# Middle phase: PSUM bank placement and tensor-engine ordering of the sample-state value broadcasts among the KV row transposes

A Trainium2 kernel in raw Bass, reviewed for correctness before it was run.

## The reference

~~~python
import jax, jax.numpy as jnp
from jax import lax
import numpy as np
D_MODEL = 1024
BATCH = 1
SEQ = 1024
DEPTH = 1
DEC_BATCH = 8
DEC_SEQ = 1
PAST_LEN = 4096
PAGE_SIZE = 128
GLA_HEADS = 4
GLA_DK = 64
GLA_DV = 128
GLA_GATE_RANK = 16
GLA_GATE_TEMP = 16.0
GLA_CHUNK = 64
NSA_HEADS = 8
NSA_KV_HEADS = 2
NSA_GROUP = NSA_HEADS // NSA_KV_HEADS
NSA_HEAD_DIM = 64
CMP_LEN = 32
CMP_STRIDE = 16
CMP_HIDDEN = 128
SEL_BLOCK = 64
SEL_TOPK = 16
WINDOW = 512
NSA_QBLK = 64
D_FF = 4 * D_MODEL
EPS = 1e-6
NEG_SCORE = -1e9
FORCE_SCORE = 1e9
GLA_QK_W = GLA_HEADS * GLA_DK
GLA_V_W = GLA_HEADS * GLA_DV
NSA_Q_W = NSA_HEADS * NSA_HEAD_DIM
NSA_KV_W = NSA_KV_HEADS * NSA_HEAD_DIM
MIX_WIDTH = GLA_V_W + NSA_Q_W
IN_SIZES = (GLA_QK_W, GLA_QK_W, GLA_V_W, GLA_V_W, GLA_GATE_RANK, NSA_Q_W, 6 * NSA_KV_W, 3 * NSA_HEADS)
IN_WIDTH = 2 * GLA_QK_W + 2 * GLA_V_W + GLA_GATE_RANK + NSA_Q_W + 6 * NSA_KV_W + 3 * NSA_HEADS
kernel_name = 'hymba_gla_nsa_sandwich_decoder_step'
def rms_norm(x, w):
    xf = x.astype(jnp.float32)
    y = xf * lax.rsqrt(jnp.mean(xf * xf, axis=-1, keepdims=True) + EPS)
    return (y * w.astype(jnp.float32)).astype(x.dtype)
def masked_softmax(s, mask):
    s = jnp.where(mask, s.astype(jnp.float32), -1e30)
    m = jnp.max(s, axis=-1, keepdims=True)
    e = jnp.where(mask, jnp.exp(s - m), 0.0)
    return e / jnp.maximum(jnp.sum(e, axis=-1, keepdims=True), 1e-30)
def alibi_slopes():
    h = jnp.arange(1, NSA_HEADS + 1, dtype=jnp.float32)
    return (2.0 ** (-8.0 * h / NSA_HEADS)).reshape(NSA_KV_HEADS, NSA_GROUP)
def project(h, w_in, w_gla_gate, b_gla_gate):
    B, T, _ = h.shape
    z = jnp.einsum('btd,de->bte', h, w_in)
    points, acc = [], 0
    for s in IN_SIZES[:-1]:
        acc += s
        points.append(acc)
    gq, gk, gv, gr, glr, nq, nkv, ng = jnp.split(z, points, axis=-1)
    gla_q = gq.reshape(B, T, GLA_HEADS, GLA_DK) * (GLA_DK ** -0.5)
    gla_k = gk.reshape(B, T, GLA_HEADS, GLA_DK)
    gla_v = gv.reshape(B, T, GLA_HEADS, GLA_DV)
    gla_g = jax.nn.log_sigmoid((glr @ w_gla_gate + b_gla_gate).astype(jnp.float32)).reshape(B, T, GLA_HEADS, GLA_DK) / GLA_GATE_TEMP
    nsa_q = nq.reshape(B, T, NSA_KV_HEADS, NSA_GROUP, NSA_HEAD_DIM).transpose(0, 2, 3, 1, 4)
    nsa_kv = nkv.reshape(B, T, 6, NSA_KV_HEADS, NSA_HEAD_DIM)
    nsa_g = jax.nn.sigmoid(ng.astype(jnp.float32)).reshape(B, T, 3, NSA_KV_HEADS, NSA_GROUP).transpose(2, 0, 3, 4, 1)[..., None]
    return gla_q, gla_k, gla_v, gla_g, gr, nsa_q, nsa_kv, nsa_g
def gla_chunked(q, k, v, g, s0):
    B, T, H, _ = q.shape
    DV = v.shape[-1]
    C = min(GLA_CHUNK, T)
    NC = T // C
    def to_chunks(a):
        return a.astype(jnp.float32).reshape(B, NC, C, H, a.shape[-1]).transpose(1, 0, 3, 2, 4)
    causal = jnp.tril(jnp.ones((C, C), dtype=bool))
    def step(S, inp):
        qc, kc, vc, gc = inp
        b = jnp.cumsum(gc, axis=2)
        qe = qc * jnp.exp(b)
        a = jnp.where(causal, jnp.einsum('bhik,bhjk->bhij', qe, kc * jnp.exp(-b)), 0.0)
        o = jnp.einsum('bhij,bhjv->bhiv', a, vc) + jnp.einsum('bhik,bhkv->bhiv', qe, S)
        b_last = b[:, :, -1:, :]
        S = jnp.exp(b_last[:, :, 0, :, None]) * S + jnp.einsum('bhjk,bhjv->bhkv', kc * jnp.exp(b_last - b), vc)
        return S, o
    S, o = lax.scan(step, s0.astype(jnp.float32), (to_chunks(q), to_chunks(k), to_chunks(v), to_chunks(g)))
    return o.transpose(1, 0, 3, 2, 4).reshape(B, T, H, DV), S
def gla_recurrent(q, k, v, g, s0):
    def step(S, inp):
        qt, kt, vt, gt = inp
        S = jnp.exp(gt)[..., None] * S + kt[..., None] * vt[..., None, :]
        return S, jnp.einsum('bhk,bhkv->bhv', qt, S)
    seq = lambda a: a.astype(jnp.float32).transpose(1, 0, 2, 3)
    S, o = lax.scan(step, s0.astype(jnp.float32), (seq(q), seq(k), seq(v), seq(g)))
    return o.transpose(1, 0, 2, 3), S
def gla_output(o, r, gain):
    B, T = o.shape[:2]
    o = o * lax.rsqrt(jnp.mean(o * o, axis=-1, keepdims=True) + EPS) * gain.astype(jnp.float32)
    return (o.reshape(B, T, GLA_V_W) * jax.nn.silu(r.astype(jnp.float32))).astype(r.dtype)
def compress(rows, w1, pe, w2):
    B, L, Hk, Dh = rows.shape
    x = rows.transpose(0, 2, 1, 3).reshape(B * Hk, L, Dh)
    hid = lax.conv_general_dilated(x, w1.astype(x.dtype), (CMP_STRIDE,), 'VALID', dimension_numbers=('NWC', 'WIO', 'NWC'))
    hid = hid + jnp.einsum('jd,jdf->f', pe, w1).astype(hid.dtype)
    out = jax.nn.gelu(hid) @ w2
    return out.reshape(B, Hk, out.shape[1], Dh)
def cmp_attend(qg, q_pos, kc, vc, slopes):
    n = kc.shape[2]
    end = jnp.arange(n) * CMP_STRIDE + CMP_LEN - 1
    dist = (q_pos[:, None] - end[None, :]).astype(jnp.float32)
    s = jnp.einsum('bhgtd,bhnd->bhgtn', qg, kc).astype(jnp.float32) * (NSA_HEAD_DIM ** -0.5) - slopes[None, :, :, None, None] * dist
    p = masked_softmax(s, dist >= 0)
    return jnp.einsum('bhgtn,bhnd->bhgtd', p.astype(vc.dtype), vc), p
def select_blocks(p_cmp, q_pos, L):
    n_cmp = p_cmp.shape[-1]
    n_sel = -(-L // SEL_BLOCK)
    cs = jnp.arange(n_cmp) * CMP_STRIDE
    ss = jnp.arange(n_sel) * SEL_BLOCK
    overlap = ((cs[:, None] < ss[None, :] + SEL_BLOCK) & (cs[:, None] + CMP_LEN > ss[None, :])).astype(jnp.float32)
    imp = jnp.einsum('bhgtn,ns->bhts', p_cmp, overlap)
    cur = (q_pos // SEL_BLOCK)[:, None]
    j = jnp.arange(n_sel)[None, :]
    valid = j <= cur
    forced = (j == 0) | (j == cur) | (j == cur - 1)
    score = jnp.where(valid, jnp.where(forced, FORCE_SCORE, imp), NEG_SCORE)
    vals, idx = lax.top_k(score, min(SEL_TOPK, n_sel))
    return idx, vals > 0.5 * NEG_SCORE
def to_blocks(rows):
    B, L, Hk, Dh = rows.shape
    n_sel = -(-L // SEL_BLOCK)
    rows = jnp.pad(rows, ((0, 0), (0, n_sel * SEL_BLOCK - L), (0, 0), (0, 0)))
    return rows.reshape(B, n_sel, SEL_BLOCK, Hk, Dh).transpose(0, 3, 1, 2, 4)
def sel_attend(qg, q_pos, idx, ok, kb, vb, slopes):
    gather = jax.vmap(jax.vmap(lambda blocks, ix: blocks[ix]))
    kg = gather(kb, idx)
    vg = gather(vb, idx)
    pos = idx[..., None] * SEL_BLOCK + jnp.arange(SEL_BLOCK)
    dist = (q_pos[:, None, None] - pos).astype(jnp.float32)
    mask = ok[..., None] & (dist >= 0)
    s = jnp.einsum('bhgtd,bhtksd->bhgtks', qg, kg).astype(jnp.float32) * (NSA_HEAD_DIM ** -0.5) - slopes[None, :, :, None, None, None] * dist[:, :, None]
    B, Hk, G, Tq, K, SB = s.shape
    p = masked_softmax(s.reshape(B, Hk, G, Tq, K * SB), mask[:, :, None].reshape(B, Hk, 1, Tq, K * SB)).reshape(s.shape)
    return jnp.einsum('bhgtks,bhtksd->bhgtd', p.astype(vg.dtype), vg)
def win_attend(qg, q_pos, k, v, k_pos, slopes):
    dist = (q_pos[:, None] - k_pos[None, :]).astype(jnp.float32)
    mask = (k_pos[None, :] >= 0) & (dist >= 0) & (dist <= WINDOW)
    s = jnp.einsum('bhgtd,bshd->bhgts', qg, k).astype(jnp.float32) * (NSA_HEAD_DIM ** -0.5) - slopes[None, :, :, None, None] * dist
    p = masked_softmax(s, mask)
    return jnp.einsum('bhgts,bshd->bhgtd', p.astype(v.dtype), v)
def nsa_merge(g, o_cmp, o_slc, o_win, dtype):
    o = g[0] * o_cmp + g[1] * o_slc + g[2] * o_win
    B, Hk, G, T, Dh = o.shape
    return o.transpose(0, 3, 1, 2, 4).reshape(B, T, NSA_Q_W).astype(dtype)
def nsa_prompt(qg, kv, gates, cmp_k, cmp_v, slopes):
    B, Hk, G, T, Dh = qg.shape
    pos = jnp.arange(T)
    kc = compress(kv[:, :, 0], *cmp_k)
    vc = compress(kv[:, :, 1], *cmp_v)
    o_cmp, p_cmp = cmp_attend(qg, pos, kc, vc, slopes)
    idx, ok = select_blocks(p_cmp, pos, T)
    kb = to_blocks(kv[:, :, 2])
    vb = to_blocks(kv[:, :, 3])
    pad = ((0, 0), (WINDOW, 0), (0, 0), (0, 0))
    kw = jnp.pad(kv[:, :, 4], pad)
    vw = jnp.pad(kv[:, :, 5], pad)
    qb = min(NSA_QBLK, T)
    nqb = T // qb
    band = WINDOW + qb
    def blockify(a, axis):
        shape = a.shape[:axis] + (nqb, qb) + a.shape[axis + 1:]
        return jnp.moveaxis(a.reshape(shape), axis, 0)
    def one_block(args):
        n, q_blk, idx_blk, ok_blk = args
        start = n * qb
        q_pos = start + jnp.arange(qb)
        o_s = sel_attend(q_blk, q_pos, idx_blk, ok_blk, kb, vb, slopes)
        k_pos = start - WINDOW + jnp.arange(band)
        o_w = win_attend(q_blk, q_pos, lax.dynamic_slice_in_dim(kw, start, band, axis=1),
                         lax.dynamic_slice_in_dim(vw, start, band, axis=1), k_pos, slopes)
        return o_s, o_w
    o_slc, o_win = lax.map(one_block, (jnp.arange(nqb), blockify(qg, 3), blockify(idx, 2), blockify(ok, 2)))
    unblock = lambda a: jnp.moveaxis(a, 0, 3).reshape(B, Hk, G, T, Dh)
    return nsa_merge(gates, o_cmp, unblock(o_slc), unblock(o_win), qg.dtype)
def nsa_sample(qg, kv_new, gates, past, win_buf, cmp_k, cmp_v, slopes):
    B, Hk, G, Tn, Dh = qg.shape
    P = past.shape[1]
    Wb = win_buf.shape[1]
    pos = P + jnp.arange(Tn)
    rows = jnp.concatenate([past, kv_new[:, :, :4].astype(past.dtype)], axis=1)
    kc = compress(rows[:, :, 0], *cmp_k)
    vc = compress(rows[:, :, 1], *cmp_v)
    o_cmp, p_cmp = cmp_attend(qg, pos, kc, vc, slopes)
    idx, ok = select_blocks(p_cmp, pos, P + Tn)
    o_slc = sel_attend(qg, pos, idx, ok, to_blocks(rows[:, :, 2]), to_blocks(rows[:, :, 3]), slopes)
    wrows = jnp.concatenate([win_buf, kv_new[:, :, 4:].astype(win_buf.dtype)], axis=1)
    k_pos = P - Wb + jnp.arange(Wb + Tn)
    o_win = win_attend(qg, pos, wrows[:, :, 0], wrows[:, :, 1], k_pos, slopes)
    return nsa_merge(gates, o_cmp, o_slc, o_win, qg.dtype), wrows[:, -Wb:]
def finish(x, y_gla, y_nsa, w_out, norm_mix_post, norm_ffn_pre, norm_ffn_post, w_ff_up, w_ff_down):
    y = jnp.concatenate([y_gla, y_nsa], axis=-1) @ w_out
    x = x + rms_norm(y, norm_mix_post)
    h = rms_norm(x, norm_ffn_pre)
    u = jnp.square(jax.nn.relu(h @ w_ff_up))
    return x + rms_norm(u @ w_ff_down, norm_ffn_post)
def setup_inputs(seed: int = 0) -> dict:
    key = jax.random.key(seed)
    ks = jax.random.split(key, 24)
    n_pages = PAST_LEN // PAGE_SIZE
    used = DEC_BATCH * n_pages
    n_pool = used + max(1, used // 4)
    win_rows = min(WINDOW, PAST_LEN)
    f32 = jnp.float32
    nrm = lambda k, shape, scale: jax.random.normal(k, shape, f32) * scale
    gain = lambda k, n: 1.0 + 0.05 * jax.random.normal(k, (DEPTH, n), f32)
    page_table = jax.random.permutation(ks[5], n_pool)[:used].reshape(DEC_BATCH, n_pages).astype(jnp.int32)
    return {
        'x_prompt': nrm(ks[0], (BATCH, SEQ, D_MODEL), 1.0),
        'x_sample': nrm(ks[1], (DEC_BATCH, DEC_SEQ, D_MODEL), 1.0),
        'cache_nsa_kv': nrm(ks[2], (DEPTH, n_pool, PAGE_SIZE, 4, NSA_KV_HEADS, NSA_HEAD_DIM), 1.0),
        'state_nsa_win': nrm(ks[3], (DEPTH, DEC_BATCH, win_rows, 2, NSA_KV_HEADS, NSA_HEAD_DIM), 1.0),
        'state_gla': nrm(ks[4], (DEPTH, DEC_BATCH, GLA_HEADS, GLA_DK, GLA_DV), 0.5),
        'page_table': page_table,
        'norm_mix_pre': gain(ks[6], D_MODEL),
        'norm_mix_post': gain(ks[7], D_MODEL),
        'w_in': nrm(ks[8], (DEPTH, D_MODEL, IN_WIDTH), D_MODEL ** -0.5),
        'w_gla_gate': nrm(ks[9], (DEPTH, GLA_GATE_RANK, GLA_QK_W), GLA_GATE_RANK ** -0.5),
        'b_gla_gate': nrm(ks[10], (DEPTH, GLA_QK_W), 0.1),
        'gla_norm': gain(ks[11], GLA_DV),
        'w_cmpk_1': nrm(ks[12], (DEPTH, CMP_LEN, NSA_HEAD_DIM, CMP_HIDDEN), (CMP_LEN * NSA_HEAD_DIM) ** -0.5),
        'pe_cmpk': nrm(ks[13], (DEPTH, CMP_LEN, NSA_HEAD_DIM), 0.1),
        'w_cmpk_2': nrm(ks[14], (DEPTH, CMP_HIDDEN, NSA_HEAD_DIM), CMP_HIDDEN ** -0.5),
        'w_cmpv_1': nrm(ks[15], (DEPTH, CMP_LEN, NSA_HEAD_DIM, CMP_HIDDEN), (CMP_LEN * NSA_HEAD_DIM) ** -0.5),
        'pe_cmpv': nrm(ks[16], (DEPTH, CMP_LEN, NSA_HEAD_DIM), 0.1),
        'w_cmpv_2': nrm(ks[17], (DEPTH, CMP_HIDDEN, NSA_HEAD_DIM), CMP_HIDDEN ** -0.5),
        'w_out': nrm(ks[18], (DEPTH, MIX_WIDTH, D_MODEL), MIX_WIDTH ** -0.5),
        'norm_ffn_pre': gain(ks[19], D_MODEL),
        'norm_ffn_post': gain(ks[20], D_MODEL),
        'w_ff_up': nrm(ks[21], (DEPTH, D_MODEL, D_FF), D_MODEL ** -0.5),
        'w_ff_down': nrm(ks[22], (DEPTH, D_FF, D_MODEL), D_FF ** -0.5),
    }
def reference(x_prompt, x_sample, cache_nsa_kv, state_nsa_win, state_gla, page_table,
              norm_mix_pre, norm_mix_post, w_in, w_gla_gate, b_gla_gate, gla_norm,
              w_cmpk_1, pe_cmpk, w_cmpk_2, w_cmpv_1, pe_cmpv, w_cmpv_2, w_out,
              norm_ffn_pre, norm_ffn_post, w_ff_up, w_ff_down):
    slopes = alibi_slopes()
    xp, xs = x_prompt, x_sample
    Bp, T, _ = xp.shape
    Bs = xs.shape[0]
    n_pages = page_table.shape[1]
    page = cache_nsa_kv.shape[2]
    kv_p, kv_s, win_p, win_s, gla_p, gla_s = [], [], [], [], [], []
    for l in range(DEPTH):
        cmp_k = (w_cmpk_1[l], pe_cmpk[l], w_cmpk_2[l])
        cmp_v = (w_cmpv_1[l], pe_cmpv[l], w_cmpv_2[l])
        tail = (w_out[l], norm_mix_post[l], norm_ffn_pre[l], norm_ffn_post[l], w_ff_up[l], w_ff_down[l])
        h = rms_norm(xp, norm_mix_pre[l])
        gq, gk, gv, gg, gr, nq, nkv, ng = project(h, w_in[l], w_gla_gate[l], b_gla_gate[l])
        o, S = gla_chunked(gq, gk, gv, gg, jnp.zeros((Bp, GLA_HEADS, GLA_DK, GLA_DV), jnp.float32))
        y_nsa = nsa_prompt(nq, nkv, ng, cmp_k, cmp_v, slopes)
        xp = finish(xp, gla_output(o, gr, gla_norm[l]), y_nsa, *tail)
        kv_p.append(nkv[:, :, :4])
        win_p.append(nkv[:, -min(WINDOW, T):, 4:])
        gla_p.append(S)
        h = rms_norm(xs, norm_mix_pre[l])
        gq, gk, gv, gg, gr, nq, nkv, ng = project(h, w_in[l], w_gla_gate[l], b_gla_gate[l])
        o, S = gla_recurrent(gq, gk, gv, gg, state_gla[l])
        past = cache_nsa_kv[l][page_table].reshape(Bs, n_pages * page, 4, NSA_KV_HEADS, NSA_HEAD_DIM)
        y_nsa, new_win = nsa_sample(nq, nkv, ng, past, state_nsa_win[l], cmp_k, cmp_v, slopes)
        xs = finish(xs, gla_output(o, gr, gla_norm[l]), y_nsa, *tail)
        kv_s.append(nkv[:, :, :4])
        win_s.append(new_win)
        gla_s.append(S)
    return (xp, xs, jnp.stack(kv_p), jnp.stack(kv_s), jnp.stack(win_p), jnp.stack(win_s), jnp.stack(gla_p), jnp.stack(gla_s))
_drawn_inputs = setup_inputs
def setup_inputs(seed=0):
    import zlib
    import numpy as np
    out = dict(_drawn_inputs(seed))
    spreads = {}
    factors = {'pe_cmpk': 8.0}
    for name, (base, spread) in spreads.items():
        noise = np.random.default_rng([zlib.crc32(name.encode()), seed]).standard_normal(out[name].shape)
        drawn = base * np.exp(spread * noise) if base else spread * noise
        out[name] = __import__('jax').numpy.asarray(drawn.astype(out[name].dtype))
    for name, factor in factors.items():
        out[name] = (out[name] * factor).astype(out[name].dtype)
    return out
~~~

## The kernel before

This version failed with a data race:

~~~text
PsumBankConflict: PSUM bank conflict (core 0): DVE READ(PS) and the earlier PE WRITE(PS) both use PSUM bank 3, partitions 0-31, and nothing orders them: the earlier instruction is PE instruction #761 and engine DVE is only synchronized with PE instructions through #760. Two engines may not access one 2048-byte PSUM bank within the same 32-partition quadrant at the same time, reads included and whether or not their bytes overlap (here partitions 0-63 on PE and 0-127 on DVE): the bank is one single-ported RAM per partition and the hardware does not arbitrate. On trn2 the NEFF runs to completion and NRT reports TRAINIUM_NC_ERROR_TYPE_PSUM_COLLISION (NRT_EXEC_COMPLETED_WITH_ERR, code 1004), a colliding read can return corrupted data and a colliding Activation or DVE write is mostly dropped; measured for every pairing of a PE write, an Activation read or write and a DVE read or write in one block, clean across quadrants and across banks. Order the two with a semaphore wait, or put them on different banks. (neuron-cc's scheduler fences such pairs, in a pass concourse does not run; Tile serializes the accesses to each PSUM bank.)
Prior Instruction I-1641 :  PE Matmult wait:S[dg_ready]>=8 out=[dt.float32@PS_set+1792:[[4096, 64], [1, 256]]] in=[dt.float32@Z_set+24248:[[24768, 128], [256, 2], [1, 128]], dt.float32@ones_set:[[128, 128], [1, 64]]] start_tensor_calc=True stop_tensor_calc=True tile_size=(128, 64) tile_position=(0, 0) 
[cut]
~~~

Parts that the change does not touch are left out, as marked.

~~~python
from contextlib import ExitStack
import concourse.bass as bass
from concourse import mybir
FP32 = mybir.dt.float32
INT32 = mybir.dt.int32
ALU = mybir.AluOpType
ACT = mybir.ActivationFunctionType
AX = mybir.AxisListType
ds = bass.ds
D = 1024
T = 1024
B = 8
N = T + B
P = 128
KD = D // P
CH = N // 3
PAST = 4096
PAGE = 128
NPAGES = PAST // PAGE
WIN = 512
GH, DK, DV = 4, 64, 128
CHUNK = 64
H, KVH, HD = 8, 2, 64
G = H // KVH
CLEN, CSTR, CHID = 32, 16, 128
SELB = 64
TOPK = 16
DFF = 4096
EPS = 1e-6
MASKED = -1e30
FLOOR = -1e20
QT = T // P
C_GQ, C_GK, C_GV, C_GR = 0, 256, 512, 1024
C_GLR, C_NQ, C_KV, C_NG = 1536, 1552, 2064, 2832
RANK = 16
NGATE = 3 * H
Z_GQ, Z_GK, Z_GV, Z_GR, Z_Q, Z_KV, Z_SM = 0, 2, 4, 8, 12, 16, 22
NCP = (T - CLEN) // CSTR + 1
NCS = (PAST + 1 - CLEN) // CSTR + 1
NSELS = PAST // SELB + 1
RSEL, RWIN, RCMP = 1024, 640, 119
# ... lines 42 to 58 left out
def layout(nc, ctx, M):
    def sb(name, shape, dt=FP32):
        return ctx.enter_context(nc.sbuf_tensor(name, shape, dt))
# ... lines 62 to 87 left out
    M.PS = ctx.enter_context(nc.psum_tensor("PS", [P, 8, 512], FP32))
    M.sems = {}
    def sem(name):
        if name not in M.sems:
            M.sems[name] = ctx.enter_context(nc.semaphore(name))
# ... lines 93 to 136 left out
HN = N // 2
CW = HN // 2
KQ = 4
M1, M2, M6, M5, M7, M3, M4 = range(7)
SPREAD = (M1, M6, M5, M4)
ADDED = (M2, M7, M3)
# ... lines 143 to 227 left out
def phase_norms(nc, M, A, O, use, front, back):
    NT = QT + 1
    LAG, PLAG = (0, 0) if front is None else (2, 3)
# ... lines 231 to 368 left out
def phase_project(nc, M, A):
    NP = 11
# ... lines 371 to 446 left out
def sample_constants(M):
    K = M.K = Mem()
# ... lines 449 to 464 left out
def phase_mid(nc, M, A, O):
    G4 = H // KVH
    S, HT2 = M.sem, T // 2
    K = sample_constants(M)
    Xf = M.X[:, :, :].rearrange("p a n -> p (a n)")
    G = Xf[:, 0:2 * N].rearrange("p (a n) -> p a n", a=2)
# ... lines 471 to 495 left out
    RS, RW, RC = M.srow[:, 0:RSEL], M.srow[:, RSEL:RSEL + RWIN], M.srow[:, RSEL + RWIN:RSEL + RWIN + RCMP]
    sig = [M.Z[:, Z_KV + s, :] for s in range(2)]
    EXP = ACT.Exp
    DS, OB, X, VT, KT = 0, 2, 4, 6, 7
# ... lines 500 to 507 left out
    orr, oev = S("o_ready"), S("o_moved")
    st_l, egr, dgr, vb, stg, stn, qsr = (S(x) for x in ("state_loaded", "eg_ready", "dg_ready", "vb_ready", "state_decayed",
                                                        "state_new", "qs_ready"))
    so, soe, glas, x2_r, sgm, t1r = S("so_ready"), S("so_moved"), S("gla_stored"), S("cmp_x"), S("r_sigmoid"), S("r_gated")
# ... lines 512 to 525 left out
    with nc.Block() as block:
        @block.sync
        def _(sp):
# ... lines 529 to 548 left out
            for b2 in range(2):
                for c in range(4):
                    sp.dma_start(K.grow[32 * c + 8 * b2:32 * c + 8 * b2 + 8, :, :], M.sg[:, 1:3, b2::2],
                                 allow_slow_non_contiguous=True).then_inc(growl, 16)
                sp.dma_start(K.gcm[8 * b2:8 * b2 + 8, :], M.sg[:, 0, b2::2], allow_slow_non_contiguous=True)\
                  .then_inc(growl, 16)
            sp.wait_ge(stn, B)
            sp.dma_start(O["gla_sample"][0].rearrange("b (a q) k v -> (q k) b a v", q=2), state).then_inc(glas, 16)
            sp.wait_ge(str_, 2 * QT)
            sp.dma_start(O["gla_prompt"][0, 0].rearrange("(a q) k v -> (q k) a v", q=2), Sr[:, 2 * QT % 5]).then_inc(glas, 16)
            sp.wait_ge(growl, 16 * 10)
            sp.wait_ge(stored[0], 16 * 8)
            sp.wait_ge(stored[1], 16 * 6)
            sp.wait_ge(glas, 32)
        @block.gpsimd
        def _(pool):
            pool.tensor_copy(M.zs[:, :, :], M.Z[:, 0:22, T:N]).then_inc(zsr, 1)
            pool.memset(cut, 1.0).then_inc(consts, 1)
            pool.memset(tri, 1.0).then_inc(consts, 1)
            pool.wait_ge(consts, 2)
            pool.memset(cut[:, 0:HT2:CHUNK], 0.0).then_inc(consts, 1)
            pool.affine_select(out=tri, in_=tri, compare_op=ALU.is_ge, fill=0.0, base=0,
                               pattern=[[1, P]], channel_multiplier=-1).then_inc(consts, 1)
            pool.wait_ge(consts, 4)
            pool.affine_select(out=tri[:, CHUNK:P], in_=tri[:, CHUNK:P], compare_op=ALU.is_ge, fill=0.0,
                               base=-CHUNK, pattern=[[0, CHUNK]], channel_multiplier=1).then_inc(consts, 1)
            pool.wait_ge(zsr, 1)
            for b in range(B):
                if b >= 1:
                    pool.wait_ge(vb, b)
                pool.tensor_tensor(dg, M.ident[:, :].rearrange("p (a n) -> p a n", a=1).to_broadcast([P, GH, P]),
                                   M.zs[:, Z_GV:Z_GV + 4, b:b + 1].to_broadcast([P, GH, P]), ALU.mult).then_inc(dgr, 1)
            pool.wait_ge(st_l, 16)
            pool.wait_ge(egr, 1)
            pool.tensor_tensor(state.rearrange("p b a v -> p (b a) v"), state.rearrange("p b a v -> p (b a) v"),
                               eg.rearrange("p b a -> p (b a)").rearrange("p (x y) -> p x y", y=1)
                               .to_broadcast([P, 2 * B, DV]), ALU.mult).then_inc(stg, 1)
            for t in range(QT):
                s = t % 2
                pool.wait_ge(*by(t))
                pool.wait_ge(turned, 7 * t + 7)
                pool.tensor_copy(M.Z[:, Z_KV + 3, cols(t)], st[:, s, 384:512])
                pool.tensor_copy(M.Z[:, Z_KV + 5, cols(t)], st[:, s, 640:768]).then_inc(vcop, 1)
            for h in range(H):
                pool.memset(M.slope[:, h // G4, h % G4:h % G4 + 1], 2.0 ** (-8.0 * (h + 1) / H)).then_inc(slr, 1)
            for r, pat, base, cm in ((K.post, [[1, 4], [4, 4], [16, 32]], 0, 0), (K.biasw, [[1, P]], 0, 0),
                                     (K.cmpb, [[CSTR, NCS]], CLEN - 1 - PAST, 0), (K.offrow, [[1, 4], [0, 4], [4, 8]], 0, 0),
                                     (K.xrow, [[1, 32]], 0, 0), (K.pcol, [[0, 1]], 0, 1)):
                pool.iota(r, pattern=pat, base=base, channel_multiplier=cm,
                          allow_small_or_imprecise_dtypes=True).then_inc(sconst, 1)
            pool.memset(K.gsum, 1.0).then_inc(sconst, 1)
            g4 = K.gsum.rearrange("p (g x) -> p g x", x=G4)
            pool.wait_ge(sconst, 7)
            pool.affine_select(out=g4, in_=g4, compare_op=ALU.is_ge, fill=0.0, base=0,
                               pattern=[[-G4, 4], [0, G4]], channel_multiplier=1).then_inc(sconst, 1)
            pool.wait_ge(sconst, 8)
            pool.affine_select(out=g4, in_=g4, compare_op=ALU.is_ge, fill=0.0, base=G4 - 1,
                               pattern=[[G4, 4], [0, G4]], channel_multiplier=-1).then_inc(sconst, 1)
            pool.wait_ge(orr, QT)
            pool.wait_ge(stored[0], 16 * 8)
            pool.wait_ge(stored[1], 16 * 6)
            for r, pat, base in ((RS, [[1, RSEL]], -(T - P)), (RW, [[1, RWIN]], -WIN),
                                 (RC, [[CSTR, RCMP]], CLEN - 1 - (T - P))):
                pool.iota(r, pattern=pat, base=base, channel_multiplier=-1,
                          allow_small_or_imprecise_dtypes=True).then_inc(tm, 1)
            pool.wait_ge(tm, 3)
            for r, pat, base in ((RS, [[-1, RSEL]], T - P), (RW, [[-1, RWIN]], WIN),
                                 (RC, [[-CSTR, RCMP]], T - P - (CLEN - 1))):
                pool.affine_select(out=r, in_=r, compare_op=ALU.is_ge, fill=MASKED, base=base, pattern=pat,
                                   channel_multiplier=1).then_inc(tm, 1)
            pool.wait_ge(tm, 6)
            pool.affine_select(out=RW, in_=RW, compare_op=ALU.is_ge, fill=MASKED, base=0, pattern=[[1, RWIN]],
                               channel_multiplier=-1).then_inc(tm, 1)
        @block.tensor
        def _(pe):
            def kv_rows(t):
                n, b0 = (P if t < QT else B), kv_bank(t)
                if t == 1:
                    pe.wait_ge(absd, 2)
                    pe.wait_ge(mind, 2)
                if t >= 2:
                    pe.wait_ge(*by(t - 2))
                for j in range(6):
                    nc.tensor.transpose(M.PS[0:n, b0 + j // 4, (j % 4) * P:(j % 4 + 1) * P],
                                        M.Z[:, Z_KV + j, t * P:t * P + n], M.ident[:, :]).then_inc(turned, 1)
                if t < QT:
                    nc.tensor.transpose(M.PS[:, b0 + 1, 256:256 + 40], M.Z[0:40, Z_SM, t * P:t * P + n],
                                        M.ident[0:40, 0:40]).then_inc(turned, 1)
            def new_values(b):
                pe.wait_ge(dgr, b + 1)
                for q in range(2):
                    last = nc.tensor.matmul(M.PS[q * DK:(q + 1) * DK, b // 2, b % 2 * 256:b % 2 * 256 + 256],
                                            M.ones[:, 0:DK], dg[:, q:4:2, :], start=True, stop=True)
                last.then_inc(vb, 1)
            def turn(t):
                if t >= 1:
                    pe.wait_ge(vke, t)
                else:
                    pe.wait_ge(*by(QT))
                pe.wait_ge(qkr, 2 * (t // 4) + 2)
                for h in range(GH):
                    nc.tensor.transpose(M.PS[:, VT, h * P:(h + 1) * P], M.Z[:, Z_GV + h, cols(t)], M.ident[:, :])
                for a in range(2):
                    last = nc.tensor.transpose(M.PS[:, KT, a * P:(a + 1) * P], E3[:, a, cols(t)], M.ident[:, :])
                last.then_inc(vtd, 1)
            def scores(t):
                if t >= 1:
                    pe.wait_ge(amr, t)
                else:
                    pe.wait_ge(*by(QT - 1))
                pe.wait_ge(qkr, 2 * (t // 4) + 1)
                for a in range(2):
                    for q in range(2):
                        r = slice(q * DK, (q + 1) * DK)
                        last = nc.tensor.matmul(M.PS[:, X + q, a * P:(a + 1) * P], E2[r, a, cols(t)],
                                                M.Z[r, Z_GQ + a, cols(t)], start=True, stop=True)
                last.then_inc(ar, 1)
            def increments(t):
                pe.wait_ge(vke, t + 1)
                if t >= 1:
                    pe.wait_ge(str_, 2 * t)
                else:
                    pe.wait_ge(stn, B)
                for c in range(2):
                    for a in range(2):
                        for q in range(2):
                            last = nc.tensor.matmul(M.PS[q * DK:(q + 1) * DK, DS + c, a * P:(a + 1) * P],
                                                    kltk[c * CHUNK:(c + 1) * CHUNK, t % 2, a, q * DK:(q + 1) * DK],
                                                    vtk[c * CHUNK:(c + 1) * CHUNK, t % 2, 2 * a + q, :],
                                                    start=True, stop=True)
                last.then_inc(dsr, 1)
            def outputs(t):
                pe.wait_ge(amr, t + 1)
                if t >= 1:
                    pe.wait_ge(oev, t)
                for a in range(2):
                    for q in range(2):
                        nc.tensor.matmul(M.PS[:, OB + q, a * P:(a + 1) * P], vtk[:, t % 2, 2 * a + q, :],
                                         Am[:, t % 2, q, a, :], start=(a == 0), stop=False, skip_group_check=True)
                pe.wait_ge(str_, 2 * t + 1)
                for c in range(2):
                    for a in range(2):
                        for q in range(2):
                            r = slice(q * DK, (q + 1) * DK)
                            last = nc.tensor.matmul(M.PS[:, OB + q, a * P + c * CHUNK:a * P + (c + 1) * CHUNK],
                                                    Sr[r, (2 * t + c) % 5, a, :],
                                                    M.Z[r, Z_GQ + a, t * P + c * CHUNK:t * P + (c + 1) * CHUNK],
                                                    start=False, stop=True, skip_group_check=True)
                last.then_inc(orr, 1)
            def squares(h):
                pe.wait_ge(sq, h + 1)
                if h >= 2:
                    pe.wait_ge(rt, h - 1)
                for c in range(3):
                    last = nc.tensor.matmul(M.PS[:, 3 * (h % 2) + c, 0:CH], M.ones[:, :],
                                            M.Z[:, h, c * CH:(c + 1) * CH], start=True, stop=True)
                last.then_inc(ss, 1)
            def compress_bias():
                pe.wait_ge(w_l, 96)
                pe.wait_ge(vke, QT)
                for v in range(2):
                    for j in range(16):
                        last = nc.tensor.matmul(M.PS[:, 6, 500 + v:501 + v], w1[:, v, j, :], M.pe[:, v, j:j + 1],
                                                start=(j == 0), stop=(j == 15))
                last.then_inc(conv, 1)
            def compress(v):
                pe.wait_ge(x2_r, v + 1)
                if v == 0:
                    pe.wait_ge(hbr, 1)
                for j in range(16):
                    last = nc.tensor.matmul(M.PS[:, 6 + v, 0:2 * NCP], w1[:, v, j, :],
                                            x2[:, v, :, j % 8, j // 8:j // 8 + NCP], start=(j == 0), stop=(j == 15))
                last.then_inc(conv, 1)
            for a in range(2):
                for c in range(3):
                    last = nc.tensor.matmul(M.PS[:, 3 * a + c, 0:CH], M.wg[:, a * P:(a + 1) * P],
                                            M.Z[0:RANK, Z_SM, c * CH:(c + 1) * CH], start=True, stop=True)
                last.then_inc(xg, 1)
            kv_rows(0)
            kv_rows(1)
            for b in range(4):
                new_values(b)
            kv_rows(2)
            kv_rows(3)
            for b in range(4, B):
                new_values(b)
            for t in range(4, QT + 1):
                kv_rows(t)
            turn(0)
            scores(0)
            increments(0)
            turn(1)
            for t in range(QT):
                if t + 1 < QT:
                    scores(t + 1)
                    increments(t + 1)
                if t + 2 < QT:
                    turn(t + 2)
                outputs(t)
            pe.wait_ge(oev, QT)
            for b in range(B):
                for a in range(2):
                    for q in range(2):
                        r = slice(q * DK, (q + 1) * DK)
                        last = nc.tensor.matmul(M.PS[:, OB + q, a * B + b:a * B + b + 1], state[r, b, a, :],
                                                qs[r, a, b:b + 1], start=True, stop=True)
            last.then_inc(so, 1)
            compress_bias()
            compress(0)
            squares(0)
            squares(1)
            compress(1)
            squares(2)
            squares(3)
            pe.wait_ge(hidr, 2)
            for h in range(2):
                nc.tensor.matmul(M.PS[h * HD:(h + 1) * HD, 6, 0:NCP], M.w2[:, 0, :], hid[:, 0, h, :],
                                 start=True, stop=True)
            for h in range(2):
                last = nc.tensor.matmul(M.PS[0:NCP, 7, h * HD:(h + 1) * HD], hid[:, 1, h, :], M.w2[:, 1, :],
                                        start=True, stop=True)
            last.then_inc(kv_r, 1)
        @block.scalar
        def _(act):
            def kv_rows(t):
                n, b0, s = (P if t < QT else B), kv_bank(t), t % 2
                act.wait_ge(turned, 7 * t + (7 if t < QT else 6))
                if t < QT:
                    nc.scalar.activation(M.gt[:, t, :], M.PS[:, b0 + 1, 256 + RANK:256 + 40], EXP,
                                         scale=-1.0).then_inc(expd, 1)
                if s == 0:
                    if t >= 2:
                        act.wait_ge(stored[s], 16 * stores_of_slot(t - 2))
                        act.wait_ge(vcop, t - 1)
                    nc.scalar.activation(st[0:n, s, 0:512], M.PS[0:n, b0, :], ACT.Copy)
                    nc.scalar.activation(st[0:n, s, 512:768], M.PS[0:n, b0 + 1, 0:256], ACT.Copy).then_inc(rows[0], 1)
            def decays(h):
                act.wait_ge(dlr, h + 1)
                nc.scalar.activation(E2[:, :, half(h)], G[:, :, half(h)], EXP, scale=-1 / 16).then_inc(exr, 1)
                nc.scalar.activation(E3[:, :, half(h)], E3[:, :, half(h)], EXP, scale=1 / 16).then_inc(exr, 1)
                act.wait_ge(exr, 3 * h + 1)
                nc.scalar.activation(G[:, :, half(h)], G[:, :, half(h)], EXP, scale=1 / 16).then_inc(exr, 1)
            def vk(t):
                act.wait_ge(vtd, t + 1)
                if t >= 2:
                    act.wait_ge(orr, t - 1)
                nc.scalar.activation(vtk[:, t % 2], M.PS[:, VT, :].rearrange("p (a n) -> p a n", n=P), ACT.Copy)
                nc.scalar.activation(kltk[:, t % 2], M.PS[:, KT, 0:256].rearrange("p (a n) -> p a n", n=P), ACT.Copy)\
                  .then_inc(vke, 1)
            def out(t):
                act.wait_ge(orr, t + 1)
                for q in range(2):
                    last = nc.scalar.activation(M.hT[:, q:4:2, cols(t)],
                                                M.PS[:, OB + q, 0:256].rearrange("p (a n) -> p a n", n=P), ACT.Copy)
                last.then_inc(oev, 1)
            def sigmoid(h):
                if h < 2:
                    act.wait_ge(x2_r, h + 1)
                    act.wait_ge(turned, 7 * QT + 6)
                else:
                    act.wait_ge(t1r, h - 1)
                nc.scalar.activation(sig[h % 2], M.Z[:, Z_GR + h, :], ACT.Sigmoid).then_inc(sgm, 1)
            act.dma_start(O["win_sample"][0, :, 0:WIN - 1].rearrange("b r c k d -> b (r c k d)"),
                          A["state_nsa_win"][0, :, 1:WIN].rearrange("b r c k d -> b (r c k d)")).then_inc(wmove, 16)
            for br in range(3):
                act.dma_start(M.sg[:, br, :], M.Z[RANK + br * H:RANK + (br + 1) * H, Z_SM, T:N]).then_inc(sgl, 16)
            for a in range(2):
                act.wait_ge(xg, a + 1)
                if a == 1:
                    act.wait_ge(mind, 1)
                nc.scalar.activation(soft[a].rearrange("p (c n) -> p c n", n=CH), M.PS[:, 3 * a:3 * a + 3, 0:CH],
                                     ACT.Abs, bias=M.bg[:, a:a + 1]).then_inc(absd, 1)
            act.wait_ge(absd, 2)
            for a in range(2):
                nc.scalar.activation(soft[a], soft[a], EXP, scale=-1.0).then_inc(soft_r, 1)
            act.wait_ge(soft_r, 2)
            for a in range(2):
                nc.scalar.activation(soft[a], soft[a], ACT.Ln, bias=M.one[:, 0:1]).then_inc(soft_r, 1)
            kv_rows(0)
            kv_rows(1)
            act.wait_ge(g_ready, 2)
            nc.scalar.activation(eg.rearrange("p b a -> p a b"), G[:, :, T:N], EXP, scale=1 / 16).then_inc(egr, 1)
            kv_rows(2)
            decays(0)
            for t in range(3, QT + 1):
                kv_rows(t)
            act.wait_ge(sgl, 48)
            nc.scalar.activation(M.sg[:, :, :], M.sg[:, :, :], EXP, scale=-1.0).then_inc(sgate, 1)
# ... lines 837 to 842 left out
                if t >= 4:
                    sigmoid(t - 4)
                out(t)
            act.wait_ge(so, 1)
            for q in range(2):
                nc.scalar.activation(M.hT[:, q:4:2, T:N], M.PS[:, OB + q, 0:16].rearrange("p (a b) -> p a b", b=B),
                                     ACT.Copy).then_inc(soe, 1)
            act.wait_ge(soe, 2)
            act.wait_ge(oev, QT)
            for h in range(GH):
                nc.scalar.activation(M.Z[:, h, :], M.hT[:, h, :], ACT.Square).then_inc(sq, 1)
            act.wait_ge(conv, 1)
            nc.scalar.activation(M.hb, M.PS[:, 6, 500:502], ACT.Copy).then_inc(hbr, 1)
            act.wait_ge(hbr, 1)
            for v in range(2):
                act.wait_ge(conv, v + 2)
                nc.scalar.activation(hid[:, v, :, :].rearrange("p h n -> p (h n)"), M.PS[:, 6 + v, 0:2 * NCP],
                                     ACT.Gelu_apprx_tanh, bias=M.hb[:, v:v + 1]).then_inc(hidr, 1)
            for h in range(GH):
                act.wait_ge(ss, h + 1)
                nc.scalar.activation(M.Z[:, h, :].rearrange("p (c n) -> p c n", n=CH),
                                     M.PS[:, 3 * (h % 2):3 * (h % 2) + 3, 0:CH], ACT.Ln,
                                     bias=M.eps[:, 0:1], scale=1.0 / DV).then_inc(rt, 1)
            for h in range(GH):
                act.wait_ge(rt, h + 1)
                nc.scalar.activation(M.Z[:, h, :], M.Z[:, h, :], EXP, scale=-0.5).then_inc(rs, 1)
            act.wait_ge(kv_r, 1)
            nc.scalar.activation(M.kcT, M.PS[:, 6, 0:NCP], ACT.Copy)
            nc.scalar.activation(M.vcp[0:NCP, :], M.PS[0:NCP, 7, 0:P], ACT.Copy)
            act.wait_ge(wmove, 16)
        @block.vector
        def _(dve):
            ch = Chain(dve, step)
            def kv_rows(t):
                b0, s = kv_bank(t), t % 2
                dve.wait_ge(turned, 7 * t + 7)
                if t >= 2:
                    dve.wait_ge(stored[s], 16 * stores_of_slot(t - 2))
                    dve.wait_ge(vcop, t - 1)
                nc.vector.tensor_copy(st[:, s, 0:512], M.PS[:, b0, :])
                dve.wait_ge(expd, t + 1)
                nc.vector.tensor_copy(st[:, s, 512:768], M.PS[:, b0 + 1, 0:256]).then_inc(rows[1], 1)
            def decay_sums(h):
                for a in range(2):
                    nc.vector.tensor_tensor_scan(G[:, a, half(h)], cut, G[:, a, half(h)], 0.0, ALU.mult, ALU.add)\
                      .then_inc(scan, 1)
                dve.wait_ge(scan, 2 * h + 2)
                for a in range(2):
                    g4 = G[:, a, half(h)].rearrange("p (c n) -> p c n", n=CHUNK)
                    ends = g4[:, :, CHUNK - 1:CHUNK].to_broadcast([P, HT2 // CHUNK, CHUNK])
                    last = nc.vector.tensor_tensor(E3[:, a, half(h)].rearrange("p (c n) -> p c n", n=CHUNK), ends, g4,
                                                   ALU.subtract)
                last.then_inc(dlr, 1)
            def decayed(h):
                dve.wait_ge(exr, 3 * h + 3)
                q = M.Z[:, Z_GQ:Z_GQ + 2, half(h)]
                nc.vector.scalar_tensor_tensor(out=q, in0=q, scalar=DK ** -0.5, in1=G[:, :, half(h)], op0=ALU.mult,
                                               op1=ALU.mult)
                nc.vector.tensor_tensor(E2[:, :, half(h)], M.Z[:, Z_GK:Z_GK + 2, half(h)], E2[:, :, half(h)], ALU.mult)\
                  .then_inc(qkr, 1)
                nc.vector.tensor_tensor(E3[:, :, half(h)], M.Z[:, Z_GK:Z_GK + 2, half(h)], E3[:, :, half(h)], ALU.mult)\
                  .then_inc(qkr, 1)
            def mask(t):
                dve.wait_ge(ar, t + 1)
                if t >= 2:
                    dve.wait_ge(orr, t - 1)
                for q in range(2):
                    last = nc.vector.tensor_tensor(Am[:, t % 2, q],
                                                   M.PS[:, X + q, 0:256].rearrange("p (a n) -> p a n", n=P),
                                                   tri.rearrange("p (a n) -> p a n", a=1).to_broadcast([P, 2, P]),
                                                   ALU.mult)
                last.then_inc(amr, 1)
            def states(t):
                dve.wait_ge(dsr, t + 1)
                for c in range(2):
                    n = 2 * t + c
                    if n >= 4:
                        dve.wait_ge(orr, (n - 4) // 2 + 1)
                    for a in range(2):
                        end = t * P + (c + 1) * CHUNK - 1
                        last = nc.vector.scalar_tensor_tensor(
                            out=Sr[:, (n + 1) % 5, a, :], in0=Sr[:, n % 5, a, :], scalar=G[:, a, end:end + 1],
                            in1=M.PS[:, DS + c, a * P:(a + 1) * P], op0=ALU.mult, op1=ALU.add)
                    last.then_inc(str_, 1)
                    dve.wait_ge(str_, n + 1)
            def new_state(b):
                dve.wait_ge(vb, b + 1)
                for a in range(2):
                    last = nc.vector.scalar_tensor_tensor(out=state[:, b, a, :],
                                                          in0=M.PS[:, b // 2, b % 2 * 256 + a * P:b % 2 * 256 + (a + 1) * P],
                                                          scalar=M.zs[:, Z_GK + a, b:b + 1], in1=state[:, b, a, :],
                                                          op0=ALU.mult, op1=ALU.add)
                last.then_inc(stn, 1)
            def even_odd(v):
                for h in range(2):
                    for q in range(2):
                        src = M.Z[h * HD:(h + 1) * HD, Z_KV + v, 0:T].rearrange("p (n r q) -> p q r n", r=8, q=2)
                        last = nc.vector.tensor_copy(x2[q * HD:(q + 1) * HD, v, h, :, :], src[:, q, :, :])
                last.then_inc(x2_r, 1)
            def gated(h):
                dve.wait_ge(sgm, h + 1)
                nc.vector.tensor_tensor(M.Z[:, Z_GR + h, :], M.Z[:, Z_GR + h, :], sig[h % 2], ALU.mult).then_inc(t1r, 1)
            def sample_consts_1():
                nc.vector.memset(K.gcm, 0.0)
                nc.vector.memset(K.grow, 0.0).then_inc(growz, 1)
                ch(nc.vector.memset(K.Qz, 0.0))
                dve.wait_ge(zsr, 1)
                for b2 in range(2):
                    for k in range(KVH):
                        r = slice(k * HD, (k + 1) * HD)
                        nc.vector.tensor_scalar(K.Qz[r, b2::2, 8 * b2 + G4 * k:8 * b2 + G4 * k + G4],
                                                M.zs[r, Z_Q:Z_Q + 4, b2::2].rearrange("p g b -> p b g"), HD ** -0.5, None,
                                                ALU.mult)
                nc.vector.tensor_scalar_mul(qs, M.zs[:, Z_GQ:Z_GQ + 2, :], DK ** -0.5).then_inc(qsr, 1)
                ch(nc.vector.reduce_sum(K.selr, M.ident[:, :].rearrange("p (c x) -> p x c", x=32), AX.X))
                nc.vector.tensor_copy(K.cmat.rearrange("p (c x) -> p c x", x=32),
                                      K.selr.rearrange("p (c x) -> p c x", c=1).to_broadcast([P, 4, 32]))
            def sample_consts_2():
                dve.wait_ge(sconst, 9)
                dve.wait_ge(slr, H)
                dve.wait_ge(S("pages_loaded"), 256)
                ch(nc.vector.tensor_tensor(K.t16.rearrange("p (b h) -> p b h", b=2),
                                           K.selr[:, 0:16].rearrange("p (b h) -> p b h", b=2),
                                           M.slope.rearrange("p k g -> p (k g)").rearrange("p (b h) -> p b h", b=1)
                                           .to_broadcast([P, 2, H]), ALU.mult))
                ch(nc.vector.reduce_sum(K.slcol, K.t16, AX.X))
                ch(nc.vector.tensor_tensor(K.xrow, K.xrow, K.selr, ALU.mult))
                ch(nc.vector.reduce_sum(K.pm, K.xrow, AX.X))
                ch(nc.vector.tensor_tensor(K.c32, K.pcol, K.pm, ALU.subtract))
                for out_, m, a in ((K.rowc[:, 0:1], 16.0, -float(PAST)), (K.rowc[:, 1:2], 16.0, float(2048 - PAST)),
                                   (K.winc, 4.0, -float(WIN))):
                    ch(nc.vector.tensor_scalar(out_, K.c32, m, a, ALU.mult, ALU.add))
                ch(nc.vector.tensor_scalar(K.biasw, K.biasw, K.winc, None, ALU.add))
                ch(nc.vector.tensor_scalar(K.rowc, K.rowc, K.slcol, None, ALU.mult))
                nc.vector.tensor_scalar(K.biasw, K.biasw, K.slcol, None, ALU.mult)
                nc.vector.tensor_scalar(K.cmpb, K.cmpb, K.slcol, None, ALU.mult)
                ch(nc.vector.tensor_tensor(K.offrow, K.offrow, M.ident[:, :], ALU.mult))
                ch(nc.vector.reduce_sum(K.off, K.offrow, AX.X))
                ch(nc.vector.tensor_copy(K.ptf, M.pt[:, :]))
                ch(nc.vector.tensor_scalar(K.ptf, K.ptf, float(PAGE // 4), K.off, ALU.mult, ALU.add))
                nc.vector.tensor_copy(M.idx[:, :], K.ptf)
            for a in (1, 0):
                dve.wait_ge(xg, a + 1)
                if a == 0:
                    dve.wait_ge(absd, 1)
                nc.vector.tensor_scalar(G[:, a, :].rearrange("p (c n) -> p c n", n=CH), M.PS[:, 3 * a:3 * a + 3, 0:CH],
                                        M.bg[:, a:a + 1], 0.0, ALU.add, ALU.min).then_inc(mind, 1)
            nc.vector.memset(Sr[:, 0], 0.0)
            sample_consts_1()
            kv_rows(1)
            dve.wait_ge(mind, 2)
            for a in range(2):
                dve.wait_ge(soft_r, 3 + a)
                nc.vector.tensor_tensor(G[:, a, :], G[:, a, :], soft[a], ALU.subtract).then_inc(g_ready, 1)
            dve.wait_ge(consts, 5)
            dve.wait_ge(g_ready, 2)
            decay_sums(0)
            kv_rows(3)
            dve.wait_ge(stg, 1)
            for b in range(B):
                new_state(b)
            decayed(0)
            kv_rows(5)
            dve.wait_ge(egr, 1)
            decay_sums(1)
            kv_rows(7)
            mask(0)
            states(0)
            decayed(1)
            for t in range(QT):
                if t + 1 < QT:
                    mask(t + 1)
                    states(t + 1)
                if t in (1, 2):
                    even_odd(t - 1)
                if t == 3:
                    dve.wait_ge(expd, QT)
                    dve.wait_ge(sgate, 1)
                    for n, buf in enumerate((M.gt, M.sg)):
# ... lines 1022 to 1034 left out
def phase_attend(nc, M, A):
    PW = T + RWIN + 64
    SEL0, WIN0, CMP0 = 0, T, T + RWIN
    CMP, SEL, WINB = 0, 1, 2
# ... lines 1039 to 1043 left out
    NSLOT = 4
# ... lines 1045 to 1049 left out
    SU = [(qt, gp) for qt in order_qt for gp in range(2)]
    NSU = len(SU)
# ... lines 1052 to 1091 left out
    with nc.Block() as block:
# ... lines 1093 to 1110 left out
        def _(act):
# ... lines 1112 to 1134 left out
            for n in range(-2, NSU):
                J = stages(n)
# ... lines 1137 to 1148 left out
        def _(dve):
# ... lines 1150 to 1198 left out
            for n in range(-2, NSU):
                J = stages(n)
# ... lines 1201 to 1211 left out
        def _(pe):
# ... lines 1213 to 1255 left out
            for n in range(-2, NSU):
                J = stages(n)
# ... lines 1258 to 1267 left out
def phase_sample(nc, M, A, O):
    K, S = M.K, M.sem
    NG, NS, NPAIR, R = 8, 3, B // 2, 16
    SEG = (127, 128)
# ... lines 1272 to 1281 left out
    PT = Zf[:, 22568:23720].rearrange("p (k x) -> p k x", x=P)
# ... lines 1283 to 1292 left out
    SW = M.misc[:, 0:64].rearrange("p (w x) -> p w x", w=2)
# ... lines 1294 to 1310 left out
    SN, GS, PD, PCT, MT, BK, LM, PTT, PTW, PV, YT = range(1, 12)
    CEX, PCV, EX, PTV, PWV, OV, YV = range(1, 8)
    SNV, CMX, IMR, PENR, PCG, MMR, NRP, NGR, WR = range(1, 10)
# ... lines 1314 to 1319 left out
    LAST = 16 * (B - 1) + 40
    CONV = 9
# ... lines 1322 to 1733 left out
def phase_mix_out(nc, M, A):
    NP = KD // 2
# ... lines 1736 to 1789 left out
def phase_ffn(nc, M, A, O):
    NP = 32
# ... lines 1792 to 1887 left out
OUTS = [
# ... lines 1889 to 1893 left out
    ("win_sample", (1, B, WIN, 2, KVH, HD)),
    ("gla_prompt", (1, 1, GH, DK, DV)),
    ("gla_sample", (1, B, GH, DK, DV)),
]
def build(nc, A, O):
    M = Mem()
# ... lines 1900 to 1911 left out
def kernel(**inputs):
# ... lines 1913 to 1917 left out
    for name, x in inputs.items():
        x = np.ascontiguousarray(x)
        arrays[f"in_{name}"] = x
        A[name] = nc.dram_tensor(f"in_{name}", x.shape, mybir.dt.from_np(x.dtype), kind="ExternalInput").ap()
    for name, shape in OUTS:
        O[name] = nc.dram_tensor(f"out_{name}", shape, FP32, kind="ExternalOutput").ap()
# ... lines 1924 to 1927 left out
~~~

## The change

The change removes the PSUM bank conflict between the tensor engine, which broadcasts the new sample values, and the vector engine, which folds them into the GLA state. Each of the eight batch entries now goes to bank `b % 4`, with the second four in the upper half of the bank. Entry `b >= 4` waits on `stn` until the vector engine has consumed entry `b - 4` from the same bank. More KV row transposes are issued before the second four, so that the tensor engine has work while it waits.

~~~diff
--- before.py
+++ after.py
@@ -635,10 +635,12 @@
                     nc.tensor.transpose(M.PS[:, b0 + 1, 256:256 + 40], M.Z[0:40, Z_SM, t * P:t * P + n],
                                         M.ident[0:40, 0:40]).then_inc(turned, 1)
             def new_values(b):
                 pe.wait_ge(dgr, b + 1)
+                if b >= 4:
+                    pe.wait_ge(stn, b - 3)
                 for q in range(2):
-                    last = nc.tensor.matmul(M.PS[q * DK:(q + 1) * DK, b // 2, b % 2 * 256:b % 2 * 256 + 256],
+                    last = nc.tensor.matmul(M.PS[q * DK:(q + 1) * DK, b % 4, b // 4 * 256:b // 4 * 256 + 256],
                                             M.ones[:, 0:DK], dg[:, q:4:2, :], start=True, stop=True)
                 last.then_inc(vb, 1)
             def turn(t):
                 if t >= 1:
@@ -728,12 +730,13 @@
             kv_rows(1)
             for b in range(4):
                 new_values(b)
             kv_rows(2)
-            kv_rows(3)
+            for t in range(3, 6):
+                kv_rows(t)
             for b in range(4, B):
                 new_values(b)
-            for t in range(4, QT + 1):
+            for t in range(6, QT + 1):
                 kv_rows(t)
             turn(0)
             scores(0)
             increments(0)
@@ -928,9 +931,9 @@
             def new_state(b):
                 dve.wait_ge(vb, b + 1)
                 for a in range(2):
                     last = nc.vector.scalar_tensor_tensor(out=state[:, b, a, :],
-                                                          in0=M.PS[:, b // 2, b % 2 * 256 + a * P:b % 2 * 256 + (a + 1) * P],
+                                                          in0=M.PS[:, b % 4, b // 4 * 256 + a * P:b // 4 * 256 + (a + 1) * P],
                                                           scalar=M.zs[:, Z_GK + a, b:b + 1], in1=state[:, b, a, :],
                                                           op0=ALU.mult, op1=ALU.add)
                 last.then_inc(stn, 1)
             def even_odd(v):
~~~

## The check

The check is the build for the chip, then a run in the instruction-level simulator with its race detector on. The run must end, and the outputs must be finite and agree with the reference within bounds. The ways it can end:

A. it passes
B. a data race: two accesses to the same memory (SBUF, PSUM or DRAM) that nothing orders, a PSUM bank conflict among them
C. a semaphore race: a wait that different increments can meet, or an increment or clear that is not ordered with a wait and can change what the wait sees
D. deadlock or hang: instructions wait on each other for ever, whether the build finds the cycle, the simulator stops, or the run times out
E. NaN or inf turns up in an output or on the way
F. wrong values: finite, but they differ from the reference by more than the check allows
G. a read of memory that was never written or still holds another tile's data, or an access out of bounds
H. the build refuses the kernel: no space, an operand or instruction that the hardware rules do not allow, or a check of the builder such as low-precision accumulation
I. the chip stops the program with an error

## The review, before the run

**PSUM banks 0-3, `new_values` against `new_state`.** PE writes bank `b % 4` at column `b // 4 * 256`. DVE reads the same bank and columns after `dve.wait_ge(vb, b + 1)`. The indices agree on both sides, and 256 columns hold two values of `a` times 128.
- For b = 4..7, `pe.wait_ge(stn, b - 3)` puts the second write into a bank after the DVE read of the first.
- No later entry writes the bank while DVE reads entry b, so the old bank 3 collision is closed.
- The first four now also touch banks 2 and 3. The earlier gate matmuls there were read by ACT and DVE, and `kv_rows(1)` on PE waits `absd` 2 and `mind` 2 before `new_values(0)`. That is safe.
- `increments(0)` reuses banks 0 and 1 only after `stn >= B`. That is safe.

**KV banks.** `kv_bank` is not shown. `kv_rows(0)` runs without a wait beside gate matmuls in banks 0-5, and reuse waits on `by(t - 2)`, so it presumably alternates 6/7 and 4/5. That does not overlap banks 0-3.

**Liveness, the place that deserves the least trust.** The new waits must be checked against the Pool stream, which did not change. Pool fills the single buffer `dg` for all eight entries, with `pool.wait_ge(vb, b)` before each refill. Only then does it decay `state` (`.then_inc(stg, 1)`), and only after that does it run the loop that increments `vcop`.

First cycle, through `stn`:
- PE `new_values(4)` waits `stn >= 1`.
- `stn` comes from DVE `new_state(0)`, which follows `dve.wait_ge(stg, 1)`.
- `stg` comes from Pool after its `dg` loop. The b = 5 trip of that loop waits `vb >= 5`, which is the completion of `new_values(4)`.
- PE waits for DVE, DVE for Pool, and Pool for PE. No other visible line increments `stg` or `stn`.

Second cycle, through the reordering, which is reached sooner:
- PE now issues `kv_rows(4)` before `new_values(4)`, and it waits `by(2)`, the evacuation of row tile 2.
- ACT evacuates tile 2 only after `act.wait_ge(vcop, t - 1)`, that is `vcop >= 1`.
- `vcop` is incremented only after Pool leaves the `dg` loop, whose last trip needs `vb >= 7`.
- `vb` stands at 4, because `new_values(4..6)` now sit behind `kv_rows(4)` in PE program order.
- `kv_rows(5)` has the same fault through DVE `kv_rows(3)`, which waits `vcop >= 2`.

The expected stall state:
- PE is at `kv_rows(4)` on `by(2)`.
- ACT is in `kv_rows(2)` on `vcop` 1.
- DVE is in `kv_rows(3)` on `vcop` 2.
- Pool is at b = 5 on `vb` 5, with `dgr` = 5 and `vb` = 4.

The old order was live. `kv_rows(2)` and `kv_rows(3)` wait only `by(0)` and `by(1)`, whose evacuations need no `vcop`. `new_values(4..7)` then followed with no `stn` wait, so Pool could finish its loop. The old error, at the first matmul of b = 7, confirms that the program got that far.

**Could anything fail earlier?** Before the stall PE issues the gate matmuls, `kv_rows(0..3)` and `new_values(0..3)`. Only the banks of `new_values(1..3)` differ from the old run, and the `absd`/`mind` waits order those writes. `dg` reuse is still guarded by `vb`. `consts` reaches 5 and `turned` reaches 28, so DVE gets as far as its `vcop` wait. Shapes and tile positions are unchanged in kind: outputs start at partition 0 or 64 and stay inside one bank. The change adds no arithmetic.

Undoing the reorder alone would leave the `stn`/`stg` cycle. A live version needs Pool's state decay and the `vcop` work not to depend on the later `vb` counts, or the later entries placed without a wait on `stn`.

Chances: A 1%, B 2%, C 1%, D 94%, E 0.5%, F 0.5%, G 0.5%, H 0.5%, I 0%.

Forecast: D

## The result

The version deadlocked.

~~~text
DeadlockException: Deadlock detected!
simulate(): machine quiescent with 45 timeline(s) still parked — deadlock:
  core 0 I-1441: parked on SemWait { wait: SyncWait { sync_type: semaphore, id: 131, ant_name: Some("kv_rows_act"), wait_mode: sem_ge_imm, wait_value: Some(2), wait_reg: None }, receive_overhead_ns: 0 }
  core 0 I-1500: parked on SemWait { wait: SyncWait { sync_type: semaphore, id: 163, ant_name: Some("vb_ready"), wait_mode: sem_ge_imm, wait_value: Some(5), wait_reg: None }, receive_overhead_ns: 35 }
  core 0 I-1502: parked on DeviceAcquire { device: Engine { engine: Pool, component: WAIT_STAGE }, role: OTHER, parts: DeviceParts { mask: 65535, mode: 0 } }
  core 0 I-1504: parked on DeviceAcquire { device: Engine { engine: Pool, component: WAIT_STAGE }, role: OTHER, parts: DeviceParts { mask: 65535, mode: 0 } }
  core 0 I-1506: parked on DeviceAcquire { device: Engine { engine: Pool, component: WAIT_STAGE }, role: OTHER, parts: DeviceParts { mask: 65535, mode: 0 } }
  core 0 I-1632: parked on DeviceAcquire { device: Engine { engine: PE, component: WAIT_STAGE }, role: OTHER, parts: DeviceParts { mask: 65535, mode: 0 } }
  core 0 I-1632: parked on SemWait { wait: SyncWait { sync_type: semaphore, id: 131, ant_name: Some("kv_rows_act"), wait_mode: sem_ge_imm, wait_value: Some(2), wait_reg: None }, receive_overhead_ns: 29 }
  core 0 I-1633: parked on DeviceAcquire { device: Engine { engine: PE, component: WAIT_STAGE }, role: OTHER, parts: DeviceParts { mask: 65535, mode: 0 } }
  core 0 I-1634: parked on DeviceAcquire { device: Engine { engine: PE, component: WAIT_STAGE }, role: OTHER, parts: DeviceParts { mask: 65535, mode: 0 } }
  core 0 I-1635: parked on DeviceAcquire { device: Engine { engine: PE, component: WAIT_STAGE }, role: OTHER, parts: DeviceParts { mask: 65535, mode: 0 } }
  core 0 I-1636: parked on DeviceAcquire { device: Engine { engine: PE, component: WAIT_STAGE }, role: OTHER, parts: DeviceParts { mask: 65535, mode: 0 } }
  core 0 I-1637: parked on DeviceAcquire { device: Engine { engine: PE, component: WAIT_STAGE }, role: OTHER, parts: DeviceParts { mask: 65535, mode: 0 } }
  core 0 I-1638: parked on DeviceAcquire { device: Engine { engine: PE, component: WAIT_STAGE }, role: OTHER, parts: DeviceParts { mask: 65535, mode: 0 } }
  core 0 I-1640: parked on DeviceAcquire { device: Engine { engine: PE, component: WAIT_STAGE }, role: OTHER, parts: DeviceParts { mask: 65535, mode: 0 } }
  core 0 I-1644: parked on DeviceAcquire { device: Engine { engine: PE, component: WAIT_S
~~~

## The repair

A later version passed the same check. Against the failing version:

~~~diff
--- before.py
+++ after.py
@@ -567,34 +567,41 @@
             pool.memset(tri, 1.0).then_inc(consts, 1)
             pool.wait_ge(consts, 2)
             pool.memset(cut[:, 0:HT2:CHUNK], 0.0).then_inc(consts, 1)
             pool.affine_select(out=tri, in_=tri, compare_op=ALU.is_ge, fill=0.0, base=0,
                                pattern=[[1, P]], channel_multiplier=-1).then_inc(consts, 1)
             pool.wait_ge(consts, 4)
             pool.affine_select(out=tri[:, CHUNK:P], in_=tri[:, CHUNK:P], compare_op=ALU.is_ge, fill=0.0,
                                base=-CHUNK, pattern=[[0, CHUNK]], channel_multiplier=1).then_inc(consts, 1)
             pool.wait_ge(zsr, 1)
-            for b in range(B):
+            def diagonal(b):
                 if b >= 1:
                     pool.wait_ge(vb, b)
                 pool.tensor_tensor(dg, M.ident[:, :].rearrange("p (a n) -> p a n", a=1).to_broadcast([P, GH, P]),
                                    M.zs[:, Z_GV:Z_GV + 4, b:b + 1].to_broadcast([P, GH, P]), ALU.mult).then_inc(dgr, 1)
+            def keep_values(t):
+                pool.wait_ge(*by(t))
+                pool.wait_ge(turned, 7 * t + 7)
+                pool.tensor_copy(M.Z[:, Z_KV + 3, cols(t)], st[:, t % 2, 384:512])
+                pool.tensor_copy(M.Z[:, Z_KV + 5, cols(t)], st[:, t % 2, 640:768]).then_inc(vcop, 1)
+            for b in range(5):
+                diagonal(b)
+            keep_values(0)
+            keep_values(1)
             pool.wait_ge(st_l, 16)
             pool.wait_ge(egr, 1)
             pool.tensor_tensor(state.rearrange("p b a v -> p (b a) v"), state.rearrange("p b a v -> p (b a) v"),
                                eg.rearrange("p b a -> p (b a)").rearrange("p (x y) -> p x y", y=1)
                                .to_broadcast([P, 2 * B, DV]), ALU.mult).then_inc(stg, 1)
-            for t in range(QT):
-                s = t % 2
-                pool.wait_ge(*by(t))
-                pool.wait_ge(turned, 7 * t + 7)
-                pool.tensor_copy(M.Z[:, Z_KV + 3, cols(t)], st[:, s, 384:512])
-                pool.tensor_copy(M.Z[:, Z_KV + 5, cols(t)], st[:, s, 640:768]).then_inc(vcop, 1)
+            for b in range(5, B):
+                diagonal(b)
+            for t in range(2, QT):
+                keep_values(t)
             for h in range(H):
                 pool.memset(M.slope[:, h // G4, h % G4:h % G4 + 1], 2.0 ** (-8.0 * (h + 1) / H)).then_inc(slr, 1)
             for r, pat, base, cm in ((K.post, [[1, 4], [4, 4], [16, 32]], 0, 0), (K.biasw, [[1, P]], 0, 0),
                                      (K.cmpb, [[CSTR, NCS]], CLEN - 1 - PAST, 0), (K.offrow, [[1, 4], [0, 4], [4, 8]], 0, 0),
                                      (K.xrow, [[1, 32]], 0, 0), (K.pcol, [[0, 1]], 0, 1)):
                 pool.iota(r, pattern=pat, base=base, channel_multiplier=cm,
                           allow_small_or_imprecise_dtypes=True).then_inc(sconst, 1)
             pool.memset(K.gsum, 1.0).then_inc(sconst, 1)
             g4 = K.gsum.rearrange("p (g x) -> p g x", x=G4)
~~~

## Which parts matter

Each of these was run through the same check:

- only the part of the repair at lines 576 to 576 (from `for b in range(B):`) of the failing version: deadlocked, as before
- the repair without its part at lines 586 to 591 (from `for t in range(QT):`) of the failing version: failed with a data race ("RaceCondition: Single-core race (core 0) / WRITE(Z) without proper synchronization with prior op WRITE(Z) which is Pool instruction #67, but this WRITE is only synchronized with Pool instructions through #65. / Prior Instruction I-1501 :  PL TensorCopy wait:S[kv_turned]>=7 out=[dt.float32@Z_set+19608:[[24768, 128], [1, 128]]] in=[dt.float32@srow_set+384:[[4128, 128], [1, 128]]] ")

## Why

**The fault.** In the failing version, Pool's program order is:
- the `dg` loop for all eight entries, `for b in range(B):`, with `pool.wait_ge(vb, b)` before each refill;
- the state decay, which ends in `.then_inc(stg, 1)`;
- the row copies, which end in `.then_inc(vcop, 1)`.

The tensor engine's order is `new_values(0..3)`, `kv_rows(2)`, `kv_rows(3)`, `kv_rows(4)`, `kv_rows(5)`, then `new_values(4..7)`. The change moved `kv_rows(4)` and `kv_rows(5)` ahead of the last four entries and gave those entries `pool`-dependent waits through `pe.wait_ge(stn, b - 3)`.

**The cycle that stopped the run.**
1. PE is at `kv_rows(4)`, on `pe.wait_ge(*by(t - 2))`, which is `by(2)`. The message shows I-1632 at `kv_rows_act` >= 2 on PE. The body of `by` is not printed, but the value fits tile 2, the second tile on the even side.
2. ACT produces that count at the end of its `kv_rows(2)`, behind `act.wait_ge(vcop, t - 1)`, that is `vcop` >= 1.
3. Pool's first `vcop` increment lies behind the whole `dg` loop. Pool is on `vb_ready` >= 5 at I-1500. Its only wait on `vb` is `pool.wait_ge(vb, b)`, so this is trip b = 5.
4. The fifth `vb` increment comes from `new_values(4)`, which stands behind `kv_rows(4)` in PE order. `vb` stays at 4.

The DVE side closes in the same way: its `kv_rows(3)` waits for `vcop` >= 2, and PE `kv_rows(5)` waits for `by(3)`.

**A second cycle, not reached.** `new_values(4)` waits for `stn` >= 1. DVE makes that after `dve.wait_ge(stg, 1)`. Pool makes `stg` after its `dg` loop, which needs `vb` up to 7. Restoring the old PE order would leave this cycle (not run).

**The repair.** It rearranges Pool only.
- `for b in range(5):` with `diagonal(b)` needs at most `vb` >= 4, which `new_values(0..3)` supply.
- `keep_values(0)` and `keep_values(1)` then bring `vcop` to 2. ACT can evacuate tile 2 and DVE tile 3, so PE passes `kv_rows(4)` and `kv_rows(5)`.
- The decay follows and raises `stg`, so DVE can make `stn` and `new_values(4)` can run.
- Only then does `for b in range(5, B):` ask for `vb` of 5 to 7, and `for t in range(2, QT):` copies the remaining tiles.

This cures both cycles, because the Pool steps behind `kv_rows(4)`, `kv_rows(5)` and `new_values(4)` no longer need a `vb` count from a later PE step. The new bank placement `b % 4` and the `stn` wait are unchanged in the passing version, so they are not at fault in themselves.

**The runs of parts.** Neither isolates a cycle.
- Line 576 alone turns the loop into `def diagonal(b):` that nothing calls. Then `dgr` is never raised and PE `new_values(0)` has nothing to wait for successfully. It deadlocks, but by the code for another reason.
- Without the part at lines 586 to 591, the old `for t in range(QT):` loop stays and copies tile 0 again after `keep_values(0)`. The prior write is at offset 19608 = 19 × 1032, slot `Z_KV + 3`, column 0. The repeated write is not ordered with it, hence the race. That version also lacks diagonals 5 to 7.

**Not settled.** The printed list is cut, so ACT's and DVE's waits on `vcop` come from the code. I-1441, which also waits for `kv_rows_act` >= 2, is not identified. Whether moving only the decay or only the copies would do was not run; by the code, both are needed with this PE order.

## On a chip

It would hang on the chip too: the engines run their own instruction streams and meet only through semaphores, and nothing can raise `vb` past 4. This rests on the code and on the Trainium skill page "Debugging Trainium Hangs", which lists an unsatisfiable set of semaphore waits among the causes of a hang and describes the execution timeout that follows.

## The review in hindsight

The review named the outcome and the cause. The deciding step was reading the unchanged Pool stream in order: `vcop` "is incremented only after Pool leaves the `dg` loop, whose last trip needs `vb >= 7`", set against `new_values(4..6)` now behind `kv_rows(4)`. Its predicted state, PE on `by(2)` and Pool at b = 5 on `vb` 5, matches two of the semaphore waits in the message, I-1632 and I-1500. It also saw that the `stn`/`stg` cycle waits behind the first one.

One phrase in its sketch of a cure, which follows a sentence about undoing the reorder, is incomplete if read alone: "or the later entries placed without a wait on `stn`". If the PE order is kept, removing that wait leaves the `vcop` cycle, because `new_values(4)` still stands behind `kv_rows(4)`. The first alternative it gave, freeing the decay and the `vcop` work from the later `vb` counts, is what the passing version does for the decay and the first two row copies.

The parked waits of ACT and DVE that it listed are not in the printed part of the message, so that part is supported by the code only.

## What to carry to other kernels

When a wait is added or work is moved ahead on one engine, write down the program order of every engine that the new wait, or a wait in the moved work, depends on, unchanged engines included, and follow each count back to the instruction that raises it. An engine that refills a single buffer under a count from a consumer holds back everything behind that loop, so a wait that needs something behind the loop can close a cycle. Look for more than one cycle: the first one reached can hide another. When parts of a repair are run alone, check first that the part still makes a complete program, since such a run can fail for its own reason.
